# A change to a kernel

A Trainium2 kernel in raw Bass. Each change is traced through the code before it is run; then its result is given, and at the end why.

## The inputs

From the reference program:

~~~python
D_MODEL = 1024
BATCH = 1
SEQ = 2048
DEPTH = 1
N_META = 16
RWKV_HEADS = 16
RWKV_HEAD_DIM = 64
RWKV_WIDTH = RWKV_HEADS * RWKV_HEAD_DIM
LORA_W = 64
LORA_A = 64
SB_HEADS = 16
SB_HEAD_DIM = 64
SB_WIDTH = SB_HEADS * SB_HEAD_DIM
SB_BLOCK = 128
N_BRANCH = 2
RWKV_SHIFT_COLS = 3 * RWKV_WIDTH + LORA_W + LORA_A
IN_SIZES = (RWKV_SHIFT_COLS, RWKV_WIDTH, SB_WIDTH, SB_WIDTH, SB_WIDTH, SB_WIDTH, N_BRANCH * D_MODEL)
IN_COLS = RWKV_SHIFT_COLS + RWKV_WIDTH + 4 * SB_WIDTH + N_BRANCH * D_MODEL
RMS_EPS = 1e-6
GN_EPS = 64e-5
L2_EPS = 1e-12
DECAY_SCALE = 0.6065306597126334
kernel_name = "hybrid_rwkv7_stickbreaking_gated_layer"
_drawn_inputs = setup_inputs
def setup_inputs(seed: int = 0) -> dict:
    key = jax.random.key(seed)
    ks = jax.random.split(key, 18)
    f32 = jnp.float32
    def nrm(k, shape, s):
        return jax.random.normal(k, shape, f32) * s
    return {
        "x": nrm(ks[0], (BATCH, SEQ, D_MODEL), 1.0),
        "meta_tokens": nrm(ks[1], (N_META, D_MODEL), 1.0),
        "pre_norm_g": 1.0 + nrm(ks[2], (DEPTH, D_MODEL), 0.05),
        "post_norm_g": 1.0 + nrm(ks[3], (DEPTH, D_MODEL), 0.05),
        "w_in": nrm(ks[4], (DEPTH, D_MODEL, IN_COLS), D_MODEL ** -0.5),
        "rwkv_mu": jax.random.uniform(ks[5], (DEPTH, RWKV_SHIFT_COLS), f32),
        "rwkv_w0": nrm(ks[6], (DEPTH, RWKV_WIDTH), 0.5),
        "rwkv_w_up": nrm(ks[7], (DEPTH, LORA_W, RWKV_WIDTH), 0.5 * LORA_W ** -0.5),
        "rwkv_a0": nrm(ks[8], (DEPTH, RWKV_WIDTH), 0.5),
        "rwkv_a_up": nrm(ks[9], (DEPTH, LORA_A, RWKV_WIDTH), 0.5 * LORA_A ** -0.5),
        "rwkv_k_k": 0.85 + nrm(ks[10], (DEPTH, RWKV_WIDTH), 0.05),
        "rwkv_k_a": 1.0 + nrm(ks[11], (DEPTH, RWKV_WIDTH), 0.05),
        "rwkv_r_k": nrm(ks[12], (DEPTH, RWKV_HEADS, RWKV_HEAD_DIM), 0.1),
        "rwkv_gn_g": 1.0 + nrm(ks[13], (DEPTH, RWKV_WIDTH), 0.05),
        "rwkv_gn_b": nrm(ks[14], (DEPTH, RWKV_WIDTH), 0.02),
        "w_proj_rwkv": nrm(ks[15], (DEPTH, RWKV_WIDTH, D_MODEL), RWKV_WIDTH ** -0.5),
        "w_proj_sb": nrm(ks[16], (DEPTH, SB_WIDTH, D_MODEL), SB_WIDTH ** -0.5),
        "w_out": nrm(ks[17], (DEPTH, D_MODEL, D_MODEL), D_MODEL ** -0.5),
    }
def setup_inputs(seed=0):
    import zlib
    import numpy as np
    out = dict(_drawn_inputs(seed))
    spreads = {}
    factors = {'rwkv_k_k': 7.411, 'rwkv_gn_b': 4.931}
    for name, (base, spread) in spreads.items():
        noise = np.random.default_rng([zlib.crc32(name.encode()), seed]).standard_normal(out[name].shape)
        drawn = base * np.exp(spread * noise) if base else spread * noise
        out[name] = __import__('jax').numpy.asarray(drawn.astype(out[name].dtype))
    for name, factor in factors.items():
        out[name] = (out[name] * factor).astype(out[name].dtype)
    return out
~~~

## The kernel

This version passes the check below. Parts that the changes do not touch are left out, as marked.

~~~python
from collections import namedtuple
from contextlib import ExitStack
import concourse.bass as bass
from concourse import mybir
ALU = mybir.AluOpType
ACT = mybir.ActivationFunctionType
F32 = mybir.dt.float32
F32R = mybir.dt.float32r
P = 128
D = 1024
SEQ = 2048
META = 16
HEADS = 16
DH = 64
PAIRS = HEADS // 2
KC = D // P
CHUNK = 64
PAD = CHUNK - META
TOK = PAD + META + SEQ
NCH = TOK // CHUNK
# ... lines 21 to 55 left out
def norm_phase(nc, sem, t, io, half):
    with ExitStack() as ctx:
# ... lines 58 to 64 left out
        pt = [ctx.enter_context(nc.psum_tensor(f"pt{b}{half.name}", [P, KC, P], F32)) for b in range(2)]
        s_ = lambda name: sem(f"n{half.name}_{name}")
        zeroed = s_("zeroed")
# ... lines 68 to 90 left out
        def _(act):
            def norm(n, b, m):
# ... lines 93 to 97 left out
                act.activation(std[b][0:m, :], ssum[b][0:m, :], ACT.Sqrt, scale=1.0 / D,
                               bias=t["eps"][0:m, 0:1]).then_inc(rooted, 1)
# ... lines 100 to 104 left out
        def _(pe):
            def turn(n, b, m):
# ... lines 107 to 109 left out
                for k in range(KC):
                    mm = pe.transpose(pt[b][:, k, 0:m], hn[b][0:m, k * P:(k + 1) * P], t["identity"][0:m, 0:m])
# ... lines 112 to 114 left out
        def _(dve):
# ... lines 116 to 122 left out
            def split(n, b, m, at):
# ... lines 124 to 126 left out
                for part in range(2):
                    ks = slice(4 * part, 4 * part + 4)
# ... lines 129 to 145 left out
def project_phase(nc, sem, t, io, scratch, half):
# ... lines 147 to 163 left out
    with ExitStack() as ctx:
# ... lines 165 to 183 left out
        bank = [ctx.enter_context(nc.psum_tensor(f"pp{b}{half.name}", [P, 512], F32)) for b in range(RING)]
        low_bank, up_bank, sum_bank = [ctx.enter_context(nc.psum_tensor(f"pa{b}{half.name}", [P, 512], F32)) for b in range(3)]
# ... lines 186 to 196 left out
        pool_go, sp_go = s_("pool_go"), s_("sp_go")
# ... lines 198 to 227 left out
        def _(sp):
# ... lines 229 to 235 left out
            def store_staged(k, j, name, row0):
                for g, (at, size) in enumerate(RG):
# ... lines 238 to 241 left out
                    src = stage[store_of(i)][:, 0:size]
# ... lines 243 to 260 left out
            with sp.Fori(0, PAIRS) as k:
                for j in range(BLOCKS):
# ... lines 263 to 285 left out
                    if j == BGR:
                        for g, (at, size) in enumerate(SG):
# ... lines 288 to 297 left out
                            dst = scratch["kb"][c:c + n, :, bass.ds(k, 1), :].rearrange("n p o c -> p n (o c)")
# ... lines 299 to 347 left out
        def _(pe):
            def dense(out, b, at, size):
                for c in range(KC):
                    pe.matmul(out, w_hi[b][:, c, :], t["hn_hi"][:, c, at:at + size], start=c == 0, stop=False)
                    pe.matmul(out, w_hi[b][:, c, :], t["hn_lo"][:, c, at:at + size], start=False, stop=False)
                    mm = pe.matmul(out, w_lo[b][:, c, :], t["hn_hi"][:, c, at:at + size], start=False, stop=c == KC - 1)
# ... lines 354 to 378 left out
            def centred_values(k, g, at, size):
# ... lines 380 to 384 left out
                for i, (p, width) in enumerate(pieces_of_group(size)):
                    mm = pe.matmul(up_bank[0:width, P * i:P * i + P], mix[2][:, at + p:at + p + width], t["centre"][:, :],
                                   start=True, stop=True)
                mm.then_inc(vt_pe, 1)
            def turned_values(k, g):
# ... lines 390 to 395 left out
                for i, (p, width) in enumerate(pieces_of_group(size)):
                    mm = pe.transpose(sum_bank[0:width, P * i:P * i + P], dv[:, at + p:at + p + width], t["identity"][:, :])
# ... lines 398 to 438 left out
        def _(act):
# ... lines 440 to 482 left out
            def to_stage(k, j, g, size, func):
# ... lines 484 to 487 left out
                dst = stage[s][:, 0:size]
# ... lines 489 to 668 left out
        def _(pool):
            def final_keys(k, g, at, size):
# ... lines 671 to 673 left out
                pool.sem_inc(pool_go, 1)
                pool.tensor_scalar(gain[:, at:at + size], rate[:, at:at + size], col(K_A),
                                   col(OMKA), ALU.mult, ALU.add).then_inc(gain_done, 1)
                now(pool, gain_done, k, g)
                mixes(pool, k, BK, g)
                pool.tensor_tensor(gain[:, at:at + size], gain[:, at:at + size], mix[1][:, at:at + size],
                                   ALU.mult).then_inc(kfin_done, 1)
# ... lines 681 to 683 left out
                pool.tensor_tensor(kb[:, chunks(at, size), 0, :], by_chunk(gain, at, size), grow[:, chunks(at, size), :],
                                   ALU.mult).then_inc(k_done, 1)
            def scaled_units(k, g, at, size):
                now(pool, kk_done, k, g)
                pool.tensor_tensor(rate[:, at:at + size], rate[:, at:at + size], unit[:, at:at + size],
                                   ALU.mult).then_inc(kka_done, 1)
# ... lines 690 to 694 left out
            for s in (gain_done, kfin_done, k_done, kka_done, dv_done):
                pool.sem_inc(s, G)
# ... lines 697 to 705 left out
GROUPS = QT // GROUP
# ... lines 707 to 716 left out
def rank(g):
    turn = g % (2 * GROUPS)
    return min(turn, 2 * GROUPS - 1 - turn)
# ... lines 720 to 759 left out
def attention_phase(nc, sem, t, io, scratch):
    order = attention_schedule()
    LAG, ZB, TB, KB, WB = 3, 2, 4, 4, 8
# ... lines 763 to 765 left out
    with ExitStack() as ctx:
# ... lines 767 to 785 left out
        const_in = sem("a_const_in")
# ... lines 787 to 790 left out
        half_done, total_done, y_done = sem("a_half"), sem("a_total"), sem("a_y")
        gate_in = [sem(f"a_gate_in{b}") for b in range(2)]
        y_sent = [sem(f"a_y_sent{b}") for b in range(2)]
        block = ctx.enter_context(nc.Block())
        def reach(eng, s, count):
            if count > 0:
                eng.wait_ge(s, count)
# ... lines 798 to 806 left out
        def _(sp):
            def load(head, first, last, qk_sem, v_sem):
                u = head % 2
                rows = slice(DH * head, DH * head + DH)
                low, high = slice(0, DH), slice(DH, P)
                qs = slice(P * first, P * last)
                k0 = P * first + (META if first else 0)
                ks, src = slice(k0, P * last + META), slice(PAD + k0, PAD + P * last + META)
                sp.dma_start(q_parts[u][low, qs].bitcast(F32), scratch["q_hi"][rows, qs]).then_inc(qk_sem, 16)
                sp.dma_start(q_parts[u][high, qs].bitcast(F32), scratch["q_lo"][rows, qs]).then_inc(qk_sem, 16)
                for part in (low, high):
                    sp.dma_start(k_high[u][part, ks].bitcast(F32), scratch["k_hi"][rows, src]).then_inc(qk_sem, 16)
                    sp.dma_start(k_low[u][part, ks].bitcast(F32), scratch["k_lo"][rows, src]).then_inc(qk_sem, 16)
                tiles = slice(first, last)
# ... lines 821 to 827 left out
            def load_gate(g):
                row, at = D + DH * head_of(g), 512 * rank(g)
                sp.dma_start(gate[g % 2][:, :], scratch["gates"][row:row + DH, at:at + 512]).then_inc(gate_in[g % 2], 16)
            def store_y(g):
                row, at = D + DH * head_of(g), 512 * rank(g)
                sp.dma_start(scratch["y"][row:row + DH, at:at + 512], y[g % 2][:, :]).then_inc(y_sent[g % 2], 16)
            sp.dma_start(hidden[:, :], io["hidden"]).then_inc(const_in, 16)
            for p, (first, last) in enumerate(FIRST_PARTS):
                load(0, first, last, qk_first[p], v_first[p])
            load_gate(0)
            load_gate(1)
            for g in range(GROUPS_ALL):
                sp.wait_ge(y_done, g + 1)
                store_y(g)
                if g + 2 < GROUPS_ALL:
                    load_gate(g + 2)
# ... lines 844 to 849 left out
            for b in range(2):
                sp.wait_ge(y_sent[b], 16 * (GROUPS_ALL // 2))
        @block.tensor
        def _(pe):
# ... lines 854 to 876 left out
            def turn(g, kt, num):
# ... lines 878 to 881 left out
                for r in range(seen_by(g, kt), GROUP):
                    qt = GROUP * rank(g) + r
                    src = place(g, qt) + at
                    mm = pe.transpose(turned[num % TB][0:size, P * r:P * r + P], kept[g % 2][:, src:src + size],
                                      t["identity"][:, :])
                mm.then_inc(turn_done, 1)
# ... lines 888 to 899 left out
            def values(pair):
# ... lines 901 to 906 left out
                for step in range(2):
                    for mine in left:
                        if step < len(mine):
                            out, lhs, rhs, start, stop, final = mine[step]
                            mm = pe.matmul(out, lhs, rhs, start=start, stop=stop, skip_group_check=True)
                            if final:
                                mm.then_inc(value_done, 1)
# ... lines 914 to 921 left out
            for e in order:
                if e[0] == "logits":
                    logits(*e[1:])
                else:
                    turn(*e[1:])
# ... lines 927 to 930 left out
        def _(act):
            for e in finishing(order, last_values, LAG):
                if e[0] == "logits":
# ... lines 934 to 936 left out
                    act.activation(keep[num % KB][:, 0:size], z[num % ZB][:, 0:size], ACT.Sigmoid,
                                   scale=-DH ** -0.5).then_inc(keep_done, 1)
                elif e[0] == "values":
# ... lines 940 to 944 left out
                    act.copy(w[num % WB][0:size, c0:512], turned[num % TB][0:size, c0:512]).then_inc(copied, 1)
                else:
# ... lines 947 to 949 left out
                    act.copy(low_half[:, :], acc[g % 2][DH:P, :]).then_inc(half_done, 1)
        @block.vector
        def _(dve):
            dve.wait_ge(const_in, 16)
            for e in finishing(order, last_values, LAG):
                if e[0] == "logits":
# ... lines 956 to 965 left out
                    dst = kept[g % 2][:, end - size:end][:, ::-1]
                    if first:
                        dve.tensor_tensor_scan(dst, data, hidden[:, 512 - size:][:, ::-1], 1.0,
                                               ALU.mult, ALU.max).then_inc(scanned, 1)
                    else:
                        dve.tensor_tensor_scan(dst, data, data, kept[g % 2][:, end:end + 1],
                                               ALU.mult, ALU.bypass).then_inc(scanned, 1)
                elif e[0] == "sum":
                    g = e[1]
                    dve.wait_ge(half_done, g + 1)
                    reach(dve, y_done, g)
                    dve.tensor_tensor(total[:, :], acc[g % 2][0:DH, :], low_half[:, :], ALU.add).then_inc(total_done, 1)
                    dve.wait_ge(total_done, g + 1)
                    dve.wait_ge(gate_in[g % 2], 16 * (g // 2 + 1))
                    reach(dve, y_sent[g % 2], 16 * (g // 2))
                    dve.tensor_tensor(y[g % 2][:, :], total[:, :], gate[g % 2][:, :], ALU.mult).then_inc(y_done, 1)
LEVELS = [1, 2, 4, 8, 16, 32]
LAST = len(LEVELS) - 1
HP = PAIRS // 2
Programs = namedtuple("Programs", "sync tensor scalar vector gpsimd")
def rwkv_programs(nc, sem, t, io, scratch, tail):
    with ExitStack() as ctx:
        sb = lambda name, shape, dt=F32: ctx.enter_context(nc.sbuf_tensor(name, shape, dt))
        C = CHUNK
        grid = [P, PAIRS, C]
        tri, eye = sb("tri", [P, len(LEVELS), C]), sb("eye2", [P, C])
        full = [sb(f"full{h}", [P, P]) for h in range(2)]
# ... lines 993 to 996 left out
        scores = [[sb(f"scores{h}{b}", [P, PAIRS, P]) for b in range(3)] for h in range(2)]
        gg, bg = [sb(f"gg{b}", grid) for b in range(3)], [sb(f"bg{b}", grid) for b in range(3)]
        NT, off = sb("NT", grid), [sb(f"off{lv}", grid) for lv in range(len(LEVELS))]
        T2, X = sb("T2", [P, 2, 2, HP, C]), sb("X", [P, 2, HP, C])
        TT = [sb(f"TT{b}", grid) for b in range(3)]
        LV, R = sb("LV", grid), sb("R", grid)
        S, S_sum = [sb(f"S{b}", grid) for b in range(3)], sb("S_sum", grid)
        yc, y_out = [sb(f"yc{b}", grid) for b in range(3)], [sb(f"y_out{b}", grid) for b in range(3)]
        yc_sq, rstd = sb("yc_sq", grid), [sb(f"rstd{b}", grid) for b in range(3)]
        flip = ctx.enter_context(nc.psum_tensor("flip", [P, PAIRS, P], F32))
        even = ctx.enter_context(nc.psum_tensor("even", [P, PAIRS, P], F32))
# ... lines 1008 to 1014 stand in the diff
        ar_in, kb_in, v_in = [[sem(f"r_{x}_in{b}") for b in range(3)] for x in ("ar", "kb", "v")]
        gate_in, y_sent = [[sem(f"r_{x}{b}") for b in range(3)] for x in ("gate_in", "y_sent")]
        w_first_in, w_next_in = sem("r_w_first_in"), sem("r_w_next_in")
# ... lines 1018 to 1030 stand in the diff
        def x_bank(half):
            return even[:, HP * half:HP * half + HP, :].rearrange("p k c -> p (k c)")[:, 0:HP * C].rearrange(
                "p (k c) -> p k c", c=C)
        def p_bank(half):
            return odd[:, HP * half:HP * half + HP, :].rearrange("p k c -> p (k c)").rearrange(
                "p (a k c) -> p a k c", a=2, c=C)
        lv_bank = flip[:, HP:, :].rearrange("p k c -> p (k c)").rearrange("p (k c) -> p k c", c=C)
        var_bank = flip[:, 0:HP, :].rearrange("p k c -> p (k c)").rearrange("p (k c) -> p k c", c=C)
        def sync(sp):
            sp.dma_start(tri[:, :, :], io["tri"].rearrange("p (k c) -> p k c", c=C)).then_inc(s["const_in"], 16)
            sp.dma_start(full[0][:, :], io["full_even"]).then_inc(s["const_in"], 16)
            sp.dma_start(full[1][:, :], io["full_odd"]).then_inc(s["const_in"], 16)
            sp.dma_start(eye[:, :], io["eye2"]).then_inc(s["const_in"], 16)
            def load_keys(n, b):
                sp.dma_start(KB[b][:, :, :, :], scratch["kb"][bass.ds(n, 1)].rearrange("o p k c -> p (o k) c").rearrange(
                    "p k (a c) -> p k a c", a=2)).then_inc(kb_in[b], 16)
            def load_queries(n, b):
                sp.dma_start(AR[b][:, :, :, :], scratch["ar"][bass.ds(n, 1)].rearrange("o p k c -> p (o k) c").rearrange(
                    "p k (a c) -> p k a c", a=2)).then_inc(ar_in[b], 16)
            def load_values(n, b):
                v = scratch["v_tok"][bass.ds(C * n, C), :].rearrange("p (k h c) -> p k h c", h=2, c=DH)
                sp.dma_start(VU[b][DH:P, :, 0, :], v[:, :, 0, :]).then_inc(v_in[b], 16)
                sp.dma_start(VU[b][0:DH, :, 1, :], v[:, :, 1, :]).then_inc(v_in[b], 16)
            def load_gate(tile, name, m, b):
                sp.dma_start(tile[b][:, :, :], scratch[name][bass.ds(m - 1, 1)].rearrange(
                    "o p k c -> p (o k) c")).then_inc(gate_in[b], 16)
# ... lines 1057 to 1089 stand in the diff
                    sp.wait_ge(first_low, n - 1)
                    sp.dma_start(tail["w_raw"][n % 2][:, :], weight_rows(io, n)).then_inc(w_first_in if n == 2 else w_next_in, 16)
            for b in range(3):
                sp.sem_inc(y_sent[b], 16)
            load_keys(0, 0)
            load_queries(0, 0)
            load_values(0, 0)
            for c in range(AHEAD):
                if c < 2:
                    sp.dma_start(tail["w_raw"][c][:, :], weight_rows(io, c)).then_inc(w_first_in, 16)
                sp.dma_start(tail["y_raw"][c][:, :], y_tile(scratch, c)).then_inc(y_first_in, 16)
            walk(sp, body)
        def tensor(pe):
            def body(n, b, turn):
                b1, b2 = (b + 2) % 3, (b + 1) % 3
# ... lines 1105 to 1152 stand in the diff
                            mm = pe.matmul(chain[hs, k, :], TT[b1][hs, k, :], R[hs, k, :], start=True, stop=True)
                    mm.then_inc(s["u_pe"], 1)
# ... lines 1155 to 1178 stand in the diff
                def first_product(half):
# ... lines 1180 to 1186 stand in the diff
                            mm = pe.matmul(x_bank(half)[hs, k, :], off[0][hs, HP * half + k, :], eye[hs, :], start=True, stop=True)
                    mm.then_inc(s["x_pe"], 1)
                def product(lv, half):
                    reach(pe, "off_done", (LAST + 1) * n + lv + 1)
                    if lv == 1:
                        reach(pe, "x_out", 12 * n + half + 1)
# ... lines 1193 to 1199 stand in the diff
                            mm = pe.matmul(x_bank(half)[hs, k, :], off[lv][hs, HP * half + k, :], T2[hs, half, 0, k, :],
                                           start=True, stop=True)
                    mm.then_inc(s["x_pe"], 1)
                def advance(lv, half):
                    reach(pe, "x_out", 12 * n + 2 * lv + half + 1)
# ... lines 1205 to 1237 stand in the diff
        def scalar(act):
            def body(n, b, turn):
                b1, b2 = (b + 2) % 3, (b + 1) % 3
                if inside(n, 0):
                    reach(act, "kbt_pe", n + 1)
                    for half in range(2):
                        ks = slice(HP * half, HP * half + HP)
                        act.copy(KBt[b][:, ks, :, :].rearrange("p k h c -> p k (h c)"), flip[:, ks, :]).then_inc(s["kbt_out"], 1)
                    reach(act, "st_pe", n + 1)
# ... lines 1247 to 1278 stand in the diff
                    act.wait_ge(y_first_in, 16 * AHEAD)
                    act.copy(tail["y_hi"][n - 1][:, :], tail["y_raw"][n - 1][:, :]).then_inc(y_first_high, 1)
            walk(act, body)
# ... lines 1282 to 1296 stand in the diff
                    for half in range(2):
                        reach(dve, "x_pe", 12 * n + half + 1)
                        dve.tensor_tensor(T2[:, half, 0, :, :], x_bank(half), eye[:, :].unsqueeze(1).broadcast_to([P, HP, C]),
                                          ALU.add).then_inc(s["x_out"], 1)
                for lv in range(1, LAST + 1):
                    if inside(n, 0):
                        for half in range(2):
# ... lines 1304 to 1309 stand in the diff
                        reach(dve, "s_sum", n)
# ... lines 1311 to 1321 stand in the diff
                                      tail["first_hi"][:, n - 1, :].bitcast(F32), ALU.subtract).then_inc(first_low, 1)
                    dve.wait_ge(y_first_high, n)
                    dve.tensor_tensor(tail["y_lo"][n - 1][:, :], tail["y_raw"][n - 1][:, :],
                                      tail["y_hi"][n - 1][:, :].bitcast(F32), ALU.subtract).then_inc(y_first_low, 1)
            dve.memset(S[0][:, :, :], 0.0).then_inc(s["zeroed"], 1)
            dve.sem_inc(s["s_done"], 1)
            dve.wait_ge(s["const_in"], 64)
            walk(dve, body)
        def gpsimd(pool):
            def tt(out, a, b, op, name):
                pool.tensor_tensor(out, a, b, op).then_inc(s[name], 1)
            def body(n, b, turn):
                if inside(n, 0):
                    reach(pool, "nt_out", 2 * n + 2)
                    for lv in range(len(LEVELS)):
                        reach(pool, "x_pe", 12 * (n - 1) + 2 * lv + 2)
                        tt(off[lv][:, :, :], NT[:, :, :], tri[:, lv, :].unsqueeze(1).broadcast_to(grid), ALU.mult, "off_done")
                        if lv == 0:
                            reach(pool, "t_pe", 10 * n)
                            reach(pool, "off_done", (LAST + 1) * n + 1)
# ... lines 1342 to 1363 stand in the diff
            banks_free(eng)
            for name, count in (("off_done", len(LEVELS) * NCH), ("tt_init", NCH), ("var_pe", NCH - 1), ("s_done", NCH),
                                ("rstd_done", 2 * NCH - 2), ("y_done", NCH - 1)):
                reach(eng, name, count)
            for b in range(3):
                eng.wait_ge(y_sent[b], 16 + 16 * sum(1 for m in range(1, NCH) if m % 3 == b))
        def operands_ready(eng):
            eng.wait_ge(first_low, AHEAD)
            eng.wait_ge(y_first_low, AHEAD)
        def raw_weights_ready(eng):
# ... lines 1374 to 1379 left out
Y_SLOTS, M_SLOTS, G_SLOTS = 3, 4, KC
# ... lines 1381 to 1384 left out
def weight_rows(io, wi):
    part, k = divmod(wi, KC)
    src, row = ((io["w_proj"], D), (io["w_proj"], 0), (io["w_out"], 0))[part]
    return src[row + P * k:row + P * k + P, :]
# ... lines 1389 to 1407 left out
def tail_programs(nc, sem, t, io, out, scratch, tail, w_rest, mixed, chunks):
# ... lines 1409 to 1413 left out
    with ExitStack() as ctx:
# ... lines 1415 to 1421 left out
        bank = [ctx.enter_context(nc.psum_tensor(f"bb{b}", [P, GT], F32)) for b in range(KC)]
        w_in = [sem(f"b_w_in{b}") for b in range(2)]
        y_in = [sem(f"b_y_in{b}") for b in range(Y_SLOTS)]
        gate_in = [sem(f"b_gate_in{b}") for b in range(G_SLOTS)]
# ... lines 1426 to 1458 left out
        def split_mixed_high(act, n):
# ... lines 1460 to 1462 left out
            act.copy(m_hi[n % 2][:, :, :], m_raw[n % 2][:, :, :]).then_inc(m_high, 1)
# ... lines 1464 to 1477 left out
        def branch_sync(sp):
# ... lines 1479 to 1484 left out
            def load_gate(stage, m):
                row = (D if stage < S_STAGES else 0) + P * m
                at = GT * (stage % S_STAGES)
                if stage:
                    sp.wait_ge(sent[m], 16 * stage)
                sp.dma_start(gate[m][:, :], scratch["merge"][row:row + P, at:at + GT]).then_inc(gate_in[m], 16)
# ... lines 1491 to 1499 left out
            for i in range(STEPS):
# ... lines 1501 to 1509 left out
                if k in (6, 7):
                    for m in range(M_SLOTS * (k - 6), M_SLOTS * (k - 6) + M_SLOTS):
                        load_gate(stage, m)
# ... lines 1513 to 1519 left out
        def branch_scalar(act):
            def store(stage, m):
                at = GT * (stage % S_STAGES)
                if stage < S_STAGES:
                    act.wait_ge(gated, KC * stage + m + 1)
                else:
                    act.wait_ge(added, KC * (stage - S_STAGES) + m + 1)
                act.dma_start(scratch["mixed"][P * m:P * m + P, at:at + GT], gate[m][:, :]).then_inc(sent[m], 16)
            for i in range(STEPS):
                stage, k = divmod(i, KC)
                wi = split_at(i)
                if wi is not None:
# ... lines 1532 to 1538 left out
                    act.copy(parts(wi)[0], w_raw[wi % 2][:, :]).then_inc(w_high, 1)
                if i >= AHEAD:
# ... lines 1541 to 1546 left out
                    act.copy(y_hi[b][:, :], y_raw[b][:, :]).then_inc(y_high, 1)
                if k == 2 and 1 <= stage <= S_STAGES:
                    for m in range(KC):
                        store(stage - 1, m)
                if k in (3, 4) and stage > S_STAGES:
                    for m in range(M_SLOTS * (k - 3), M_SLOTS * (k - 3) + M_SLOTS):
                        store(stage - 1, m)
            for n in range(2):
                split_mixed_high(act, n)
            for m in range(KC):
                store(STAGES - 1, m)
        def branch_tensor(pe):
            banks_free(pe)
            operands_ready(pe)
            for i in range(STEPS):
# ... lines 1562 to 1569 left out
                for m in range(KC):
                    if k == 0 and stage:
                        pe.wait_ge(gated, KC * (stage - 1) + m + 1)
                    cols = slice(P * m, P * m + P)
                    pe.matmul(bank[m][:, :], hi[:, cols], y_hi[b][:, :], start=k == 0, stop=False)
                    pe.matmul(bank[m][:, :], hi[:, cols], y_lo[b][:, :], start=False, stop=False)
                    mm = pe.matmul(bank[m][:, :], lo[:, cols], y_hi[b][:, :], start=False, stop=k == KC - 1)
                    if k == KC - 1:
                        mm.then_inc(product, 1)
                    elif m == KC - 1:
                        mm.then_inc(chunk_used, 1)
        def branch_vector(dve):
            def mix(stage):
                for m in range(KC):
                    dve.wait_ge(product, KC * stage + m + 1)
                    dve.wait_ge(gate_in[m], 16 * (stage + 1))
                    dve.tensor_tensor(gate[m][:, :], bank[m][:, :], gate[m][:, :], ALU.mult).then_inc(gated, 1)
# ... lines 1587 to 1602 left out
        def branch_gpsimd(pool):
            for n in range(KC * S_STAGES):
# ... lines 1605 to 1607 left out
                pool.tensor_tensor(gate[m][:, :], gate[m][:, :], other[n % M_SLOTS][:, :], ALU.add).then_inc(added, 1)
    with ExitStack() as ctx:
# ... lines 1610 to 1618 left out
        acc = [ctx.enter_context(nc.psum_tensor(f"oo{b}", [P, D], F32)) for b in range(2)]
# ... lines 1620 to 1627 left out
        def output_sync(sp):
# ... lines 1629 to 1633 left out
            sp.dma_start(post_g[:, :], io["post_norm_g"].broadcast_to([P, D])).then_inc(g_in, 16)
# ... lines 1635 to 1640 left out
        def output_scalar(act):
            def norm(n):
                u = n % 2
                act.wait_ge(product_o, n + 1)
                act.activation(squares[:, :], acc[u][:, :], ACT.Square, accum_out=ssum[u][:, :]).then_inc(summed, 1)
                act.wait_ge(summed, n + 1)
                act.activation(std[u][:, :], ssum[u][:, :], ACT.Sqrt, scale=1.0 / D, bias=t["eps"][:, 0:1]).then_inc(rooted, 1)
            def store(n):
                act.wait_ge(added_o, n + 1)
                act.dma_start(out[P * n:P * n + P, :], result[n % 2][:, :]).then_inc(sent_o[n % 2], 16)
            for n in range(TILES):
# ... lines 1652 to 1654 left out
                if n:
                    store(n - 1)
            store(TILES - 1)
            for u in range(2):
                act.wait_ge(sent_o[u], 16 * (TILES // 2))
        def output_tensor(pe):
            for n in range(TILES):
# ... lines 1662 to 1665 left out
                for half in range(2):
                    if n < 2:
                        banks_mixed(pe, 2 * n + half)
                    cols = slice(512 * half, 512 * half + 512)
                    for k in range(KC):
                        dst = acc[u][:, cols]
                        hi, lo = weights(k, cols)
                        pe.matmul(dst, m_hi[u][:, k, :], hi, start=k == 0, stop=False)
                        pe.matmul(dst, m_hi[u][:, k, :], lo, start=False, stop=False)
                        mm = pe.matmul(dst, m_lo[u][:, k, :], hi, start=False, stop=k == KC - 1)
                mm.then_inc(product_o, 1)
        def output_vector(dve):
            def norm(n):
                u = n % 2
                dve.wait_ge(rooted, n + 1)
                dve.reciprocal(rinv[u][:, :], std[u][:, :]).then_inc(inverted, 1)
# ... lines 1682 to 1684 left out
                dve.scalar_tensor_tensor(normed[u][:, :], acc[u][:, :], rinv[u][:, 0:1], post_g[:, :], ALU.mult,
                                         ALU.mult).then_inc(scaled, 1)
# ... lines 1687 to 1774 left out
def kernel(x, meta_tokens, pre_norm_g, post_norm_g, w_in, rwkv_mu, rwkv_w0, rwkv_w_up, rwkv_a0, rwkv_a_up,
# ... lines 1776 to 1798 left out
    before, upto = j < i, j <= i
# ... lines 1800 to 1819 left out
    for name, a in {**given, **constants}.items():
        arrays["in_" + name] = np.ascontiguousarray(a)
        io[name] = nc.dram_tensor("in_" + name, a.shape, mybir.dt.from_np(a.dtype), kind="ExternalInput").ap()
# ... lines 1823 to 1826 left out
~~~

## The check

Each version is built for the chip and then run in the instruction-level simulator with its race detector on. The run must end, and the outputs must be finite and agree with the reference within bounds. A version can fail by a data race, a semaphore race, a deadlock, NaN or inf, wrong values, a read of memory that it has not written, or a refusal by the build. The simulator fills memory that was never written with NaN and refuses most reads of bytes that still belong to an earlier tile.

## Change 1, to the kernel above

~~~diff
--- before.py
+++ after.py
@@ -1008,7 +1008,7 @@
         odd = ctx.enter_context(nc.psum_tensor("odd", [P, PAIRS, P], F32))
         chain = ctx.enter_context(nc.psum_tensor("chain", grid, F32))
         y_bank = ctx.enter_context(nc.psum_tensor("y_bank", grid, F32))
-        names = """pe_go sp_go const_in zeroed kbt_pe kbt_out st_pe nt_out st_out off_done tt_init x_pe x_out t_pe t_out
+        names = """const_in zeroed kbt_pe kbt_out st_pe nt_out st_out off_done tt_init x_pe x_out t_pe t_out tt_out
             r_pe r_out u_pe u_even u_odd s_pe s_sum s_done lv_pe lv_out y_pe yc_out sq_out var_pe std_done rstd_done
             y_n1 y_n2 y_done"""
         s = {name: sem("r_" + name) for name in names.split()}
@@ -1018,13 +1018,11 @@
         y_first_in, y_next_in = sem("r_y_first_in"), sem("r_y_next_in")
         first_high, first_low, y_first_high, y_first_low = [sem("r_" + x) for x in (
             "first_high", "first_low", "y_first_high", "y_first_low")]
-        def go(pe):
-            pe.sem_inc(s["pe_go"], 1)
         def reach(eng, name, count):
             if count > 0:
                 eng.wait_ge(s[name], count)
         def walk(eng, body):
-            for n in range(NCH + 3):
+            for n in range(NCH + 4):
                 body(n, n % 3, n // 3)
         def inside(n, back, first=0):
             return first <= n - back < NCH
@@ -1057,33 +1055,31 @@
             def paced(n, lv):
                 if inside(n, 0):
                     reach(sp, "x_pe", 12 * n + 2 * lv + 1)
-                    sp.sem_inc(s["sp_go"], 1)
             def store(m, b):
                 reach(sp, "y_done", m)
-                sp.sem_inc(s["sp_go"], 1)
                 sp.dma_start(scratch["y"][0:D, bass.ds(C * m - C, C)].rearrange("(k p) c -> p k c", p=P),
                              y_out[b][:, :, :]).then_inc(y_sent[b], 16)
             def body(n, b, turn):
                 nb, gb = (b + 1) % 3, (b + 2) % 3
                 if inside(n, -1):
+                    reach(sp, "st_pe", n - 1)
+                    load_keys(n + 1, nb)
+                if inside(n, 2, 1):
+                    reach(sp, "y_done", n - 5)
+                    paced(n, 1)
+                    load_gate(gg, "gg", n - 2, nb)
+                    paced(n, 2)
+                    load_gate(bg, "bg", n - 2, nb)
+                if inside(n, -1):
                     reach(sp, "y_pe", n - 2)
                     if n == 2:
                         reach(sp, "s_pe", n - 1)
-                    sp.sem_inc(s["sp_go"], 1)
-                    load_keys(n + 1, nb)
-                    paced(n, 1)
+                    paced(n, 4)
                     load_queries(n + 1, nb)
-                    paced(n, 2)
+                    paced(n, 5)
                     load_values(n + 1, nb)
-                if inside(n, 1, 1):
-                    reach(sp, "y_done", n - 4)
-                    sp.sem_inc(s["sp_go"], 1)
-                    paced(n, 3)
-                    load_gate(gg, "gg", n - 1, gb)
-                    paced(n, 4)
-                    load_gate(bg, "bg", n - 1, gb)
-                if inside(n, 3, 1):
-                    store(n - 3, b)
+                if inside(n, 4, 1):
+                    store(n - 4, gb)
                 if 2 <= n < 2 + AHEAD:
                     sp.wait_ge(y_first_low, n - 1)
                     sp.dma_start(tail["y_raw"][n - 2][:, :], y_tile(scratch, n - 2 + Y_SLOTS)).then_inc(y_next_in, 16)
@@ -1105,48 +1101,49 @@
                 if inside(n, 0):
                     pe.wait_ge(kb_in[b], 16 * turn + 16)
                     reach(pe, "lv_out", n)
-                    reach(pe, "std_done", n - 3)
-                    go(pe)
+                    reach(pe, "std_done", n - 4)
                     for k in range(PAIRS):
                         mm = pe.transpose(flip[:, k, :], KB[b][:, k, :, :].rearrange("p a c -> p (a c)"), t["identity"][:, :])
                     mm.then_inc(s["kbt_pe"], 1)
                     pe.wait_ge(ar_in[b], 16 * turn + 16)
                     reach(pe, "x_out", 12 * n)
                     reach(pe, "t_out", 10 * n)
-                    go(pe)
+                    reach(pe, "tt_out", 8 * n)
                     for k in range(PAIRS):
                         for h, dst in ((0, even), (1, odd)):
                             hs = slice(DH * h, DH * h + DH)
                             mm = pe.matmul(dst[:, k, :], KB[b][hs, k, :, :].rearrange("p a c -> p (a c)"),
                                            AR[b][hs, k, :, :].rearrange("p a c -> p (a c)"), start=True, stop=True)
                     mm.then_inc(s["st_pe"], 1)
-                if inside(n, 2, 1):
+                def state_part():
                     reach(pe, "yc_out", n - 3)
-                    reach(pe, "u_even", n - 1)
-                    reach(pe, "u_odd", n - 1)
-                    go(pe)
                     for k in range(PAIRS):
                         for h in range(2):
                             hs = slice(DH * h, DH * h + DH)
                             pe.matmul(y_bank[hs, k, :], S[b2][hs, k, :], AR[b2][hs, k, 1, :], start=k == 0, stop=False,
                                       skip_group_check=True)
-                    for k in range(PAIRS):
+                def value_part(quarter):
+                    reach(pe, "u_even", n - 1)
+                    reach(pe, "u_odd", n - 1)
+                    for k in range(2 * quarter, 2 * quarter + 2):
                         for h in range(2):
                             hs = slice(DH * h, DH * h + DH)
                             mm = pe.matmul(y_bank[hs, k, :], VU[b2][:, k, h, :], scores[h][b2][:, k, C:], start=False,
                                            stop=k == PAIRS - 1, skip_group_check=True)
-                    mm.then_inc(s["y_pe"], 1)
+                    if quarter == 3:
+                        mm.then_inc(s["y_pe"], 1)
                 if inside(n, 1):
                     reach(pe, "s_done", n)
-                    go(pe)
                     for k in range(PAIRS):
                         for h in range(2):
                             hs = slice(DH * h, DH * h + DH)
                             mm = pe.matmul(chain[hs, k, :], AR[b1][hs, k, 0, :], S[b1][hs, k, :], start=True, stop=True)
                     mm.then_inc(s["r_pe"], 1)
+                if inside(n, 2, 1):
+                    state_part()
+                if inside(n, 1):
                     reach(pe, "r_out", n)
                     reach(pe, "t_out", 10 * n)
-                    go(pe)
                     for k in range(PAIRS):
                         for h in range(2):
                             hs = slice(DH * h, DH * h + DH)
@@ -1155,24 +1152,23 @@
                 def next_state():
                     reach(pe, "u_even", n)
                     reach(pe, "u_odd", n)
-                    go(pe)
                     for k in range(PAIRS):
                         for h in range(2):
                             hs = slice(DH * h, DH * h + DH)
                             mm = pe.matmul(chain[hs, k, :], KBt[b1][:, k, h, :], VU[b1][:, k, h, :], start=True, stop=True)
                     mm.then_inc(s["s_pe"], 1)
-                def own_values():
+                def own_values(quarter):
                     pe.wait_ge(v_in[b], 32 * turn + 32)
                     reach(pe, "kbt_out", 2 * n + 2)
                     reach(pe, "st_out", 2 * n + 2)
-                    go(pe)
-                    for k in range(PAIRS):
+                    for k in range(2 * quarter, 2 * quarter + 2):
                         for h in range(2):
                             us, hs = slice(DH * (1 - h), DH * (1 - h) + DH), slice(DH * h, DH * h + DH)
                             mm = pe.matmul(lv_bank[hs, k, :], scores[h][b][us, k, 0:C], VU[b][us, k, h, :], start=True, stop=True)
-                    mm.then_inc(s["lv_pe"], 1)
+                    if quarter == 3:
+                        mm.then_inc(s["lv_pe"], 1)
                 def variance():
-                    reach(pe, "sq_out", n - 2)
+                    reach(pe, "sq_out", n - 3)
                     if inside(n, 0):
                         reach(pe, "kbt_out", 2 * n + 1)
                     pe.matmul(var_bank[:, :, :], t["ones_sum"][:, :], yc_sq[:, :, :], start=True, stop=True).then_inc(s["var_pe"], 1)
@@ -1180,7 +1176,6 @@
                     reach(pe, "off_done", (LAST + 1) * n + 1)
                     reach(pe, "nt_out", 2 * n + 2)
                     reach(pe, "st_out", 2 * n + 1)
-                    go(pe)
                     for k in range(HP):
                         for h in range(2):
                             hs = slice(DH * h, DH * h + DH)
@@ -1193,7 +1188,6 @@
                         reach(pe, "tt_init", n + 1)
                     else:
                         reach(pe, "t_out", 10 * n + 2 * (lv - 2) + half + 1)
-                    go(pe)
                     for k in range(HP):
                         for h in range(2):
                             hs = slice(DH * h, DH * h + DH)
@@ -1205,33 +1199,37 @@
                     if lv == 1:
                         reach(pe, "st_out", 2 * n + 2)
                         reach(pe, "tt_init", n + 1)
-                    go(pe)
-                    if lv < LAST:
-                        for k in range(HP):
-                            for h in range(2):
-                                hs = slice(DH * h, DH * h + DH)
-                                pe.matmul(p_bank(half)[hs, 0, k, :], T2[hs, half, 1, k, :], X[hs, half, k, :], start=True, stop=True)
+                    else:
+                        reach(pe, "tt_out", 8 * n + 2 * (lv - 2) + half + 1)
                     for k in range(HP):
                         for h in range(2):
                             hs = slice(DH * h, DH * h + DH)
-                            mm = pe.matmul(p_bank(half)[hs, 1, k, :], X[hs, half, k, :], T2[hs, half, 1, k, :], start=True, stop=True)
+                            if lv < LAST:
+                                mm = pe.matmul(p_bank(half)[hs, 0, k, :], T2[hs, half, 1, k, :], X[hs, half, k, :], start=True, stop=True)
+                            else:
+                                mm = pe.matmul(p_bank(half)[hs, 1, k, :], X[hs, half, k, :], T2[hs, half, 1, k, :], start=True, stop=True)
                     mm.then_inc(s["t_pe"], 1)
+                def between(lv, step):
+                    if lv <= 2 and inside(n, 0):
+                        own_values(2 * (lv - 1) + step)
+                    if 3 <= lv <= 4 and inside(n, 2, 1):
+                        value_part(2 * (lv - 3) + step)
                 if inside(n, 0):
                     first_product(0)
                     first_product(1)
                 if inside(n, 1) and n < NCH:
                     next_state()
+                if inside(n, 3, 1):
+                    variance()
                 for lv in range(1, LAST + 1):
                     if inside(n, 0):
                         product(lv, 0)
                         product(lv, 1)
+                    between(lv, 0)
+                    if inside(n, 0):
                         advance(lv, 0)
-                    if lv == 2 and inside(n, 0):
-                        own_values()
-                    if lv == 3 and inside(n, 2, 1):
-                        variance()
-                    if inside(n, 0):
                         advance(lv, 1)
+                    between(lv, 1)
             pe.wait_ge(s["const_in"], 64)
             pe.wait_ge(s["zeroed"], 1)
             walk(pe, body)
@@ -1247,32 +1245,29 @@
                     reach(act, "off_done", (LAST + 1) * n)
                     act.copy(NT[0:DH, :, :], even[0:DH, :, 0:C]).then_inc(s["nt_out"], 1)
                     act.copy(NT[DH:P, :, :], odd[DH:P, :, 0:C]).then_inc(s["nt_out"], 1)
-                if inside(n, 2, 1):
-                    reach(act, "y_pe", n - 2)
-                    reach(act, "var_pe", n - 3)
-                    reach(act, "y_done", n - 5)
-                    act.activation(yc_sq[:, :, :], y_bank[:, :, :], ACT.Square).then_inc(s["sq_out"], 1)
-                    act.copy(yc[b2][:, :, :], y_bank[:, :, :]).then_inc(s["yc_out"], 1)
                 if inside(n, 1):
                     reach(act, "u_pe", n)
                     act.copy(VU[b1][0:DH, :, 0, :], chain[0:DH, :, :]).then_inc(s["u_even"], 1)
                 for lv in range(1, LAST + 1):
+                    if inside(n, 0):
+                        for half in range(2):
+                            reach(act, "t_pe", 10 * n + 2 * (lv - 1) + half + 1)
+                            dst = T2[:, half, 0, :, :] if lv < LAST else TT[b][:, HP * half:HP * half + HP, :]
+                            act.copy(dst, p_bank(half)[:, lv // LAST, :, :]).then_inc(s["t_out"], 1)
+                    if lv == 1 and inside(n, 3, 1):
+                        reach(act, "var_pe", n - 3)
+                        act.activation(rstd[b][:, :, :], var_bank[:, :, :], ACT.Sqrt, scale=1.0 / DH,
+                                       bias=t["eps"][:, 1:2]).then_inc(s["std_done"], 1)
+                    if lv == 2 and inside(n, 0):
+                        reach(act, "lv_pe", n + 1)
+                        reach(act, "r_out", n)
+                        act.copy(LV[:, :, :], lv_bank).then_inc(s["lv_out"], 1)
                     if lv == 4 and inside(n, 2, 1):
-                        reach(act, "var_pe", n - 2)
-                        act.activation(rstd[b2][:, :, :], var_bank[:, :, :], ACT.Sqrt, scale=1.0 / DH,
-                                       bias=t["eps"][:, 1:2]).then_inc(s["std_done"], 1)
-                    if not inside(n, 0):
-                        continue
-                    for half in range(2):
-                        reach(act, "t_pe", 10 * n + 2 * (lv - 1) + half + 1)
-                        if lv < LAST:
-                            act.copy(T2[:, half, :, :, :], p_bank(half)).then_inc(s["t_out"], 1)
-                        else:
-                            act.copy(TT[b][:, HP * half:HP * half + HP, :], p_bank(half)[:, 1, :, :]).then_inc(s["t_out"], 1)
-                        if lv == 3 and half == 0:
-                            reach(act, "lv_pe", n + 1)
-                            reach(act, "r_out", n)
-                            act.copy(LV[:, :, :], lv_bank).then_inc(s["lv_out"], 1)
+                        reach(act, "y_pe", n - 2)
+                        reach(act, "var_pe", n - 3)
+                        reach(act, "y_done", n - 5)
+                        act.activation(yc_sq[:, :, :], y_bank[:, :, :], ACT.Square).then_inc(s["sq_out"], 1)
+                        act.copy(yc[b2][:, :, :], y_bank[:, :, :]).then_inc(s["yc_out"], 1)
                 if 1 <= n <= AHEAD:
                     act.wait_ge(w_first_in, 16 * max(n, 2))
                     act.copy(tail["first_hi"][:, n - 1, :], tail["w_raw"][(n - 1) % 2][:, :]).then_inc(first_high, 1)
@@ -1282,15 +1277,19 @@
         def vector(dve):
             def body(n, b, turn):
                 b1, b2 = (b + 2) % 3, (b + 1) % 3
+                def masked(h, src):
+                    reach(dve, "nt_out", 2 * n + h + 1)
+                    dve.tensor_tensor(scores[h][b][:, :, :], src[:, :, :],
+                                      full[h][:, :].unsqueeze(1).broadcast_to([P, PAIRS, P]), ALU.mult).then_inc(s["st_out"], 1)
                 if inside(n, 0):
-                    for h, src in ((0, even), (1, odd)):
-                        reach(dve, "nt_out", 2 * n + h + 1)
-                        dve.tensor_tensor(scores[h][b][:, :, :], src[:, :, :],
-                                          full[h][:, :].unsqueeze(1).broadcast_to([P, PAIRS, P]), ALU.mult).then_inc(s["st_out"], 1)
+                    masked(0, even)
                 if inside(n, 1):
                     reach(dve, "r_pe", n)
                     reach(dve, "lv_out", n)
                     dve.tensor_tensor(R[:, :, :], chain[:, :, :], LV[:, :, :], ALU.add).then_inc(s["r_out"], 1)
+                if inside(n, 0):
+                    masked(1, odd)
+                if inside(n, 1):
                     reach(dve, "u_pe", n)
                     dve.tensor_copy(VU[b1][DH:P, :, 1, :], chain[DH:P, :, :]).then_inc(s["u_odd"], 1)
                 if inside(n, 0):
@@ -1304,6 +1303,10 @@
                             reach(dve, "x_pe", 12 * n + 2 * lv + half + 1)
                             dve.tensor_tensor(X[:, half, :, :], x_bank(half), eye[:, :].unsqueeze(1).broadcast_to([P, HP, C]),
                                               ALU.add).then_inc(s["x_out"], 1)
+                        for half in range(2 if lv < LAST else 0):
+                            reach(dve, "t_out", 10 * n + 2 * (lv - 1) + half + 1)
+                            dve.transpose(T2[:, half, 1, :, :].rearrange("p k c -> p (k c)"),
+                                          T2[:, half, 0, :, :].rearrange("p k c -> p (k c)")).then_inc(s["tt_out"], 1)
                     if lv == 1 and inside(n, 1) and n < NCH:
                         reach(dve, "s_pe", n)
                         dve.tensor_tensor(S_sum[:, :, :], chain[:, :, :], S[b1][:, :, :], ALU.add).then_inc(s["s_sum"], 1)
@@ -1311,11 +1314,11 @@
                         reach(dve, "y_pe", n - 3)
                         dve.tensor_tensor(S[b][:, :, :], S_sum[:, :, :], t["w_end"][:, bass.ds(n - 1, 1), :].rearrange(
                             "p o k -> p (o k)").unsqueeze(2).broadcast_to(grid), ALU.mult).then_inc(s["s_done"], 1)
-                if inside(n, 2, 1):
-                    reach(dve, "std_done", n - 2)
+                if inside(n, 3, 1):
+                    reach(dve, "std_done", n - 3)
                     for part in range(2):
                         ks = slice(HP * part, HP * part + HP)
-                        dve.reciprocal(rstd[b2][:, ks, :], rstd[b2][:, ks, :]).then_inc(s["rstd_done"], 1)
+                        dve.reciprocal(rstd[b][:, ks, :], rstd[b][:, ks, :]).then_inc(s["rstd_done"], 1)
                 if 1 <= n <= AHEAD:
                     dve.wait_ge(first_high, n)
                     dve.tensor_tensor(tail["first_lo"][:, n - 1, :], tail["w_raw"][(n - 1) % 2][:, :],
@@ -1342,22 +1345,22 @@
                             pool.tensor_tensor(T2[:, :, 1, :, :], off[0][:, :, :].rearrange("p (a k) c -> p a k c", a=2),
                                                eye[:, :].unsqueeze(1).unsqueeze(1).broadcast_to([P, 2, HP, C]),
                                                ALU.add).then_inc(s["tt_init"], 1)
-                if inside(n, 3, 1):
-                    m = n - 3
+                if inside(n, 4, 1):
+                    m, c = n - 4, (n - 4) % 3
                     reach(pool, "rstd_done", 2 * m)
                     reach(pool, "yc_out", m)
-                    pool.wait_ge(gate_in[b], 32 * (turn - 1) + 32 * (1 if b else 0))
-                    pool.wait_ge(y_sent[b], 16 * (turn - 1) + 16 * (1 if b else 0))
-                    tt(y_out[b][:, :, :], yc[b][:, :, :], rstd[b][:, :, :], ALU.mult, "y_n1")
+                    pool.wait_ge(gate_in[c], 32 * (m // 3 + (1 if c else 0)))
+                    pool.wait_ge(y_sent[c], 16 * (m // 3 + (1 if c else 0)))
+                    tt(y_out[c][:, :, :], yc[c][:, :, :], rstd[c][:, :, :], ALU.mult, "y_n1")
                     reach(pool, "y_n1", m)
-                    tt(y_out[b][:, :, :], y_out[b][:, :, :], gg[b][:, :, :], ALU.mult, "y_n2")
+                    tt(y_out[c][:, :, :], y_out[c][:, :, :], gg[c][:, :, :], ALU.mult, "y_n2")
                     reach(pool, "y_n2", m)
-                    tt(y_out[b][:, :, :], y_out[b][:, :, :], bg[b][:, :, :], ALU.add, "y_done")
+                    tt(y_out[c][:, :, :], y_out[c][:, :, :], bg[c][:, :, :], ALU.add, "y_done")
             pool.wait_ge(s["const_in"], 64)
             walk(pool, body)
         def banks_free(eng):
             for name, count in (("kbt_out", 2 * NCH), ("st_out", 2 * NCH), ("nt_out", 2 * NCH), ("x_out", 12 * NCH),
-                                ("t_out", 10 * NCH), ("lv_out", NCH), ("r_out", NCH), ("u_even", NCH), ("u_odd", NCH),
+                                ("tt_out", 8 * NCH), ("t_out", 10 * NCH), ("lv_out", NCH), ("r_out", NCH), ("u_even", NCH), ("u_odd", NCH),
                                 ("s_sum", NCH - 1), ("yc_out", NCH - 1), ("sq_out", NCH - 1), ("std_done", NCH - 1)):
                 reach(eng, name, count)
         def settled(eng):
~~~

### Trace

1. The hunks in order.
- Names: `pe_go`, `sp_go`, `go()` go; `tt_out` is new; `walk` runs `NCH + 4` = 37 trips (NCH = 2112/64 = 33).
- Sync: `load_keys` waits on `st_pe`; gates load at lag 2 into `nb`; queries and values come later; the store moves to lag 4, slot `gb`.
- PE head: `std_done` n-4; new `tt_out` 8n; the y product splits into `state_part` and `value_part`; `state_part` sits between `r_pe` and `u_pe`.
- `own_values` in quarters; `variance` at lag 3.
- `advance`: one product per level, new `tt_out` wait; `between` places the quarters.
- ACT: copies one slot of `p_bank`; Sqrt at lv 1, `LV` at lv 2, `yc_sq` and `yc` at lv 4.
- DVE: `masked` split around `R`; new `dve.transpose` of `T2[.,0]` into `T2[.,1]`; reciprocal at lag 3.
- Pool: lag 4, slot `c`; `banks_free` gains `tt_out`.

2. Removed increments. Each `go(pe)` or `sp.sem_inc(s["sp_go"], 1)` followed waits that remain. No printed line waits on either. They carry no ordering with them.

3. Is the transpose legal and sufficient? Both operands are SBUF, fp32, [128, 256], in disjoint slots of `T2`. The Trainium skill, "VectorE: DVE Perf Modes", says the DVE transposes 32×32 blocks independently. `T2` blocks are 64×64 per head. After lv = 1..4 the merged diagonal blocks have size 2·LEVELS[lv] = 4, 8, 16, 32, judging by `LEVELS`; the `tri` constant is left out. Then off-diagonal 32-blocks are zero and a blockwise transpose equals the full one. `range(2 if lv < LAST else 0)` skips level 5, where size 64 would break it. That gives 8 `tt_out` per trip, matching `8 * n` and `8 * NCH`.

4. `T2` hazards.
- Slot 1 overwritten by the transpose against `advance(lv, half)` reading it: DVE waits `t_out` 10n+2(lv-1)+half+1, which ACT raises after `t_pe` of that count.
- Slot 0 rewritten by ACT at lv+1 against the transpose's read: `advance(lv+1)` waits `tt_out` 8n+2(lv-1)+half+1, the transpose's own count, and ACT waits that `t_pe`.
- Slot 0 against `product(lv)` reading it: `advance` waits `x_out`, which follows `x_pe`.
- Next trip's DVE write of slot 0 and pool's `tt_init` write of slot 1: PE waits `tt_out` 8n before `st_pe`, ACT's `nt_out` follows, and both writers wait behind it. n = 1: 8, all of trip 0.
- lv = LAST: `lv // LAST` = 1 reads the slot PE wrote at that level. Slot 1 of `T2` was written by `tt_out` 8n+7+half, which `advance` waits on.

5. `KB` reload. Slot `nb` held chunk n-2; its readers are the transposes and score matmuls, ended by `st_pe` = n-1. n = 2: wait 1, chunk 0 read. Closed by `reach(sp, "st_pe", n - 1)`.

6. `AR`, `VU` reload of chunk n+1 over chunk n-2. Readers of chunk n-2 now include `state_part` and `value_part` in trip n itself (`b2` = `nb`), ending with `y_pe` = n-2. Sync waits `y_pe` n-2. At n = 2 chunk 0 has no y part; `s_pe` ≥ 1 covers `next_state` of trip 1. n = 32: `inside(32, -1)` is false, no load. PE raises `y_pe` in `between(4, 1)` without needing those loads, so no cycle.

7. `y_bank` accumulation. `state_part` sets `start=k == 0` for each h, so each half's quadrants are cleared once. Intervening matmuls go to other tensors. `state_part` reads `S[b2]`, written at `s_done` n-1, waited in trip n-1. The write waits `yc_out` n-3; `sq_out` was raised earlier on ACT's FIFO queue, and `variance` of this trip also needs it later. ACT's Square of chunk n-3 precedes that copy in order, as in the old pair. `S[b]` rewrite waits `y_pe` n-3, after its reader in trip n-1.

8. `yc_sq`, `var_bank`, `rstd`. `variance` in trip n waits `sq_out` n-3 (ACT, trip n-1, lv 4). ACT's Square in trip n waits `var_pe` n-3. `var_bank` is read by Sqrt in trip n-1 (`std_done` n-4), waited before the `flip` transposes. For n ≥ 33 that wait is skipped; `sq_out` n-3 comes from lv 4 of trip n-1, after its lv 1 Sqrt on ACT. `rstd[b]` held chunk n-6, read by pool before `y_done` n-6. ACT waited `y_done` (n-1)-5 = n-6 in trip n-1. n = 7: wait 1 in trip 6. Closed there. `yc[b2]` held chunk n-5; `y_done` n-5 is waited directly.

9. `lv_bank` (bank 1 of `flip`) and `LV`. All four quarters issue by `between(2, 1)`; `lv_pe` fires on the last, and ACT reads only after it. `flip` reuse waits `lv_out` n. `LV` overwrite waits `r_out` n. Deadlock question: ACT at lv 2 waits `lv_pe`, which needs `st_out` 2n+2, `kbt_out`, `v_in`; none depends on ACT's later work.

10. DVE order. `R` needs `r_pe` n, issued by PE after `st_pe`; `masked(0)` needs only `nt_out`. `state_part` blocks on `yc_out` n-3, from the previous trip. `masked(1, odd)` precedes `advance(1)`, which waits `st_out` 2n+2. `first_product` writes `even` after `st_out` 2n+1. `masked(0, even)` could overlap ACT's second copy, but that reads `odd`. No cycle.

11. Gates and stores. Chunk m = n-2 goes to slot `nb` = m % 3, after `y_done` m-3. Pool's count: m = 1, 32; m = 3, c = 0, 32; m = 4, 64; m = 32, c = 2, 32·11 = 352, with 11 loads (2..32). Semaphore race? The next pair on that slot waits `y_done` m, after pool's wait. `y_sent`: m = 1, 16 (the preset); m = 4, 32; m = 3, 16. The store slot `gb` = (n-4) % 3. Is an increment unordered with pool's wait? Store m waits `y_done` m, after it.
Cycle check: sync in trip n waits `y_done` n-5 and then n-4. Pool's chunk n-4 needs gates from sync trip n-2 and `rstd_done` from DVE trip n-1. `load_keys(n+2)` follows the store; pool's trip n precedes needing it.

12. Tail counts. `var_pe`, `std_done`: n = 4..35, 32 = NCH-1. `y_done`: n = 5..36, 32, reached with 37 trips. `rstd_done` 64.

13. `kb_in[nb]` and `ar_in`, `v_in`: the new load's increment follows `st_pe`/`x_pe` waits that come after PE's wait on the older count; `v_in` of chunk n-2 was waited before `y_pe` n-2 or `s_pe`.

14. Weighing. No certain fault appeared. The riskiest new access is `dve.transpose` into `T2[:, half, 1]`, closed for order by `reach(dve, "t_out", ...)` and `reach(pe, "tt_out", ...)`, and for values by the `lv < LAST` guard. Remaining risks are the unseen masks, and the fp32 [128, 256] transpose at build. The forecast is a pass.

Verdict before the run: it passes the check (chance of passing: 70 in 100).

### Result

The version passed the check. It also gave the right result on a Trainium2 chip.

## Why change 1 passed

A near version failed with a data race:

~~~text
PsumBankConflict: PSUM bank conflict (core 0): Activation READ(odd) and the earlier DVE READ(odd) both use PSUM bank 4, partitions 0-31, and nothing orders them: the earlier instruction is DVE instruction #2012 and engine Activation is only synchronized with DVE instructions through #2010.
Prior Instruction I-36353 : DVE StreamTranspose wait:S[r_t_pe]>=1 out=[dt.float32@T2_set+256:[[1024, 128], [1, 256]]] in=[dt.float32@odd_set:[[1024, 128], [1, 256]]]  update:S[r_tt_out]++1
Current Instruction I-34505 : ACT TensorCopy wait:S[r_t_pe]>=1 out=[dt.float32@T2_set:[[1024, 128], [1, 256]]] in=[dt.float32@odd_set:[[1024, 128], [1, 256]]]  update:S[r_t_out]++1
~~~

From that version to this one:

~~~diff
--- before.py
+++ after.py
@@ -1305,7 +1305,7 @@
                                               ALU.add).then_inc(s["x_out"], 1)
                         for half in range(2 if lv < LAST else 0):
-                            reach(dve, "t_pe", 10 * n + 2 * (lv - 1) + half + 1)
+                            reach(dve, "t_out", 10 * n + 2 * (lv - 1) + half + 1)
                             dve.transpose(T2[:, half, 1, :, :].rearrange("p k c -> p (k c)"),
-                                          p_bank(half)[:, 0, :, :].rearrange("p k c -> p (k c)")).then_inc(s["tt_out"], 1)
+                                          T2[:, half, 0, :, :].rearrange("p k c -> p (k c)")).then_inc(s["tt_out"], 1)
                     if lv == 1 and inside(n, 1) and n < NCH:
                         reach(dve, "s_pe", n)
~~~

The tightest spot is the new `dve.transpose` beside ACT's `act.copy(dst, p_bank(half)[:, lv // LAST, :, :])`. In the near version both read `p_bank(half)`, a view of `odd`, and both waited only on `t_pe`. The message shows it: I-36353 (DVE StreamTranspose) and I-34505 (ACT TensorCopy) each carry `wait:S[r_t_pe]>=1` and read `odd_set` in bank 4, partitions 0-31, with nothing between them.

The rule comes from the Trainium skill, "PSUM — Partial Sum Buffer": two engines in one bank and quadrant at once collide, even when both only read. The message agrees.

This version takes the DVE's transpose off that bank. It reads `T2[:, half, 0, :, :]` in SBUF after `reach(dve, "t_out", 10 * n + 2 * (lv - 1) + half + 1)`, the count that ACT's copy of that level and half raises. ACT is then the only reader of what `advance` writes to `p_bank`. `reach(pe, "tt_out", 8 * n + 2 * (lv - 2) + half + 1)` holds the next `advance` until the transpose ends, which also puts ACT's copy ahead of PE's next write to that bank.

The 32×32 blockwise transpose is exact while the merged blocks are no larger than 32, which likely holds through level 4; `tri` is not printed. At `lv == LAST` ACT copies into `TT[b]`, not `T2`, so the guard `range(2 if lv < LAST else 0)` skips a repeated transpose of the level 4 values and keeps `tt_out` at 8 per trip; a version without the guard is not run.

The trace in hindsight. Step 4 decided it: `t_out` before the transpose, `tt_out` before `advance`. It treated these as `T2` hazards and never named the read-against-read bank rule that the SBUF source avoids.

Its count stands: 8n+2·3+half+1 = 8n+7+half.

Step 3 is false in "skips level 5, where size 64 would break it", and step 14 repeats it in "for values by the `lv < LAST` guard": the size 64 result goes to `TT[b]`, so `T2[:, half, 0]` still holds the level 4 values at level 5. The guard keeps the `tt_out` count, not the values.

Step 3 rested on a guess about the left-out `tri` constant. Steps 7 and 8 leaned on ACT issue order.

The pass settles both doubts of step 14: the build accepts the fp32 [128, 256] transpose, and the values agree in the simulator and on the chip.

To carry over. When a change adds a second engine that consumes a matmul result, check whether it reads the same PSUM bank and quadrant as the first reader: a shared wait on the PE's semaphore does not order two readers. Reading the SBUF copy after the first reader's own count does.
